# A change to a kernel

A Trainium2 kernel in raw Bass. Each change is traced through the code before it is run; then its result is given, and at the end why.

## The inputs

From the reference program:

~~~python
D_MODEL = 1024
BATCH = 1
SEQ = 256
DEPTH = 2
CTX_LEN = 256
GRID_W = 64
HEAD_DIM = 64
SSM_WIDTH = 512
SSM_GROUP = 16
SSM_GROUPS = SSM_WIDTH // SSM_GROUP
SSM_STATE = 64
DT_MIN = 0.001
DT_MAX = 0.1
GQA_HEADS = 8
GQA_KV_HEADS = 2
GQA_WIDTH = GQA_HEADS * HEAD_DIM
GQA_KV_WIDTH = GQA_KV_HEADS * HEAD_DIM
NA_HEADS = 8
NA_WIDTH = NA_HEADS * HEAD_DIM
NA_WIN_H = 8
NA_WIN_W = 16
Q_BLOCK = 128
ROPE_BASE = 10000.0
N_BRANCH = 3
IN_WIDTHS = (SSM_WIDTH, GQA_WIDTH, GQA_KV_WIDTH, GQA_KV_WIDTH, NA_WIDTH, NA_WIDTH, NA_WIDTH, N_BRANCH * D_MODEL)
IN_WIDTH = sum(IN_WIDTHS)
N_EXPERTS = 16
N_EXPERT_GROUPS = 4
EXPERTS_PER_GROUP = N_EXPERTS // N_EXPERT_GROUPS
TOP_K = 2
EXPERT_FF = 512
NORM_EPS = 1e-6
kernel_name = "hybrid_s5_gqa_natten_moe_dit"
~~~

The reference program's inputs, by name, type and shape:

~~~text
x: float32 [1, 256, 1024]
c: float32 [1, 1024]
ctx: float32 [1, 256, 1024]
c_ctx: float32 [1024]
w_mod: float32 [2, 1024, 6144]
b_mod: float32 [2, 6144]
norm1_g: float32 [2, 1024]
norm2_g: float32 [2, 1024]
w_in: float32 [2, 1024, 5888]
ssm_lam_re: float32 [2, 2, 32, 64]
ssm_lam_im: float32 [2, 2, 32, 64]
ssm_log_dt: float32 [2, 2, 32]
ssm_b_re: float32 [2, 2, 32, 64, 16]
ssm_b_im: float32 [2, 2, 32, 64, 16]
ssm_c_re: float32 [2, 2, 32, 16, 64]
ssm_c_im: float32 [2, 2, 32, 16, 64]
ssm_d: float32 [2, 512]
ssm_w_glu: float32 [2, 512, 512]
gqa_q_norm_g: float32 [2, 64]
gqa_k_norm_g: float32 [2, 64]
na_rpb: float32 [2, 8, 15, 31]
w_branch: float32 [2, 3, 512, 1024]
w_out: float32 [2, 1024, 1024]
router_w: float32 [1024, 16]
router_b: float32 [16]
moe_w_gate: float32 [2, 16, 1024, 512]
moe_w_up: float32 [2, 16, 1024, 512]
moe_w_down: float32 [2, 16, 512, 1024]
final_norm_g: float32 [1024]
~~~

## The kernel

This version passes the check below. Parts that the changes do not touch are left out, as marked.

~~~python
import math
from contextlib import ExitStack
import numpy as np
import concourse.bass as bass
from concourse import mybir
F32 = mybir.dt.float32
ALU = mybir.AluOpType
ACT = mybir.ActivationFunctionType
AX = mybir.AxisListType
P = 128
D = 1024
KD = D // P
CTX, LAT = 256, 256
NTOK = CTX + LAT
LAYERS = 2
# ... lines 16 to 32 left out
NEXP, EGRP = 16, 4
EXP_GROUPS = NEXP // EGRP
KF = 4
EPS = 1e-6
FAR = 1e30
ROUND = 12582912.0
SLOT = 2048
RING = 6
# ... lines 41 to 47 stand in the diff
        return 1, NEXP // SHELVES
    return e % SHELVES, e // SHELVES
ON_RING = sum(shelf(e)[0] == 0 for e in range(NEXP))
def columns(*sizes):
    at, out = 0, {}
    for name, n in sizes:
        out[name] = slice(at, at + n)
        at += n
    return out, at
MISC, N_MISC = columns(("bmod", 48), ("n1", KD), ("n2", KD), ("qg", 1), ("kg", 1))
SSM, N_SSM = columns(("lre", NGRP), ("lim", NGRP), ("ldt", NGRP), ("bre", NGRP * GRP), ("bim", NGRP * GRP),
                     ("cre", NGRP * GRP), ("cim", NGRP * GRP))
# ... lines 60 to 66 stand in the diff
PI_BELOW = 3.1415925
R_FIRST, R_SECOND, R_PICK, R_NONE = 20, 21, 22, 23
R_ROW, R_PART = 1, 4
BANKS = 4
def attention_pairs(layer):
    return [(br, i, q0, CTX if q0 < CTX else NTOK)
            for br in range(2) for i in range(KW) for q0 in range(0 if layer == 0 else CTX, NTOK, P)]
# ... lines 74 to 105 left out
    for job in fill[:IN_LOOP]:
# ... lines 107 to 110 left out
        for job in in_loop(fill, q):
# ... lines 112 to 122 left out
def slot_tables(l):
    steps = slot_steps(l)
    last = {name: i for i, (_, names) in enumerate(steps) for name in names}
    at = {name: i for i, name in enumerate(dict.fromkeys(n for _, names in steps for n in names))}
    order, done, release = list(at), 0, {}
    for i, (job, names) in enumerate(steps):
# ... lines 129 to 172 left out
AT, RELEASE = zip(*(slot_tables(l) for l in range(LAYERS)))
# ... lines 174 to 176 left out
class Link:
    def __init__(self, eng, sem):
        self.eng, self.sem, self.n = eng, sem, 0
    def __call__(self, ins, more=0):
        self.n += 1
        ins.then_inc(self.sem, 1)
        self.eng.wait_ge(self.sem, self.n + more)
def spread(ap, axis, n):
    v = ap.unsqueeze(axis)
    shape = list(v.shape)
    shape[axis] = n
    return v.broadcast_to(shape)
def backbone(nc, xT, wpack, misc, ssm, dskip, rpb, const, outT):
    ctx = ExitStack()
    with ctx:
        def sb(name, shape):
            return ctx.enter_context(nc.sbuf_tensor(name, shape, F32))
        def sem(name):
            return ctx.enter_context(nc.semaphore(name))
        def sems(name, n):
            return [sem(f"{name}{i}") for i in range(n)]
# ... lines 198 to 204 left out
        con = sb("con", [P, N_CON])
# ... lines 206 to 212 left out
        mods = sb("mods", [P, LAYERS, 6, KD, 2])
# ... lines 214 to 223 left out
        tab = ctx.enter_context(nc.sbuf_tensor("tab", [P, NEXP + 1], mybir.dt.int32))
# ... lines 225 to 227 left out
        def cut(start, shape, parts=P):
            n = int(np.prod(shape))
            assert start + n <= ARENA, (start, shape)
            v = arena[0:parts, start:start + n]
            if len(shape) > 1:
                names = "abcd"[:len(shape)]
                v = v.rearrange(f"p ({' '.join(names)}) -> p {' '.join(names)}", **dict(zip(names, shape)))
            return v, start + n
# ... lines 236 to 268 left out
        prod, a6 = cut(a6, [2, NTOK])
        z, a6 = cut(a6, [KW, NTOK])
        rt, a7 = cut(0, [24, NTOK // P, NEXP])
        hot, hot_too, hot_next = (rt.rearrange("p k t e -> p (k t e)")[:, k * 64:(k + 4) * 64]
                                  .rearrange("p (t s) -> p t s", s=BS) for k in (8, 12, 16))
        hrow, a7 = cut(a7, [D], parts=BS)
        hsT, a7 = cut(a7, [KD, BS])
# ... lines 276 to 284 stand in the diff
        rest_of = [[arena[:, third + k * SLOT:third + (k + 1) * SLOT] for k in (1, 2, 3, 0)] for l in range(LAYERS)]
        rest_of[0] += [flat(h)[:, k * SLOT:(k + 1) * SLOT] for k in range(2)]
        rest_of[1] = [h[:, :, 0:CTX], x[:, :, 0:CTX]] + rest_of[1]
        N_EARLY = [0, 2]
        N_READY = [3, RING]
        pair_rows = [[twin[t][:, j * D:(j + 1) * D] for t in range(NTOK // P)] for j in range(2)]
# ... lines 291 to 296 stand in the diff
        first_bank = [y_bank, tile_ps[:, 2, :]]
        const_in = sem("const_in")
        slot_in = sems("slot_in", RING)
        slot_used = sem("slot_used")
        tile_full, tile_free = sems("tile_full", BANKS), sems("tile_free", BANKS)
        turn_full, turn_free = sems("turn_full", 2), sems("turn_free", 2)
        out_full, out_free = sems("out_full", 2), sems("out_free", 2)
        dve_link, act_link, pool_link = sem("dve_link"), sem("act_link"), sem("pool_link")
        csil_zero, csil_done, mod_done = sem("csil_zero"), sem("csil_done"), sem("mod_done")
        sq_done, hx_done, h_done, h_odd = sem("sq_done"), sem("hx_done"), sem("h_done"), sem("h_odd")
        ssm_in = sem("ssm_in")
        u_out, ug_in, y_out, y_in = sem("u_out"), sem("ug_in"), sem("y_out"), sem("y_in")
        wm_done, carried = sem("wm_done"), sem("carried")
        trig_in, trig_out = sem("trig_in"), sem("trig_out")
        cp_other = sem("cp_other")
        pow_done, cp_done, zd_done, tm_in = sem("pow_done"), sem("cp_done"), sem("zd_done"), sem("tm_in")
        qsq_done, qnorm_done, rope_done = sem("qsq_done"), sem("qnorm_done"), sem("rope_done")
        bias_in = sem("bias_in")
        max_done, inv_done, prob_done = sem("max_done"), sem("inv_done"), sem("prob_done")
        gelu_done, glu_done, mix_done = sem("gelu_done"), sem("glu_done"), sem("mix_done")
        re_done, chosen, route_done = sem("re_done"), sem("chosen"), sem("route_done")
        twin_in, rest_in = sems("twin_in", RING), sems("rest_in", RING)
        spread_out, filled, hot_done = sem("spread_out"), sem("filled"), sem("hot_done")
        first_full, first_done = sem("first_full"), sem("first_done")
        per_block = lambda name: [sem(f"{name}_{l}") for l in range(LAYERS)]
        hrow_in, hrow_ready = per_block("hrow_in"), per_block("hrow_ready")
        turned_in, hsT_done = per_block("turned_in"), per_block("hsT_done")
# ... lines 324 to 329 stand in the diff
        fin_done, stored = sem("fin_done"), sem("stored")
        def c(name):
            return con[:, CON[name]]
        def s_(name):
            return sm[:, SSM[name]]
        def bank(job):
            return tile_ps[:, JOB[job] % BANKS, :]
        def wait_full(eng, job, beyond=0):
            n = JOB[job]
            eng.wait_ge(tile_full[n % BANKS], n // BANKS + 1 + beyond)
        def wait_taken(eng, job, beyond=0):
            n = JOB[job]
            eng.wait_ge(tile_free[n % BANKS], n // BANKS + 1 + beyond)
        def wait_bank(pe, job, beyond=0):
            n = JOB[job]
            if n >= BANKS:
                pe.wait_ge(tile_free[n % BANKS], n // BANKS + beyond)
        def full(job, ins):
            ins.then_inc(tile_full[JOB[job] % BANKS], 1)
# ... lines 349 to 354 left out
        def before(eng, e):
            return eng.value_load(tab[0:1, e:e + 1], min_val=min(e, 1) * e, max_val=MAXBLK - 1)
        def shelf_slots(l, e):
            return (ring_slots, twin, rest_of[l])[shelf(e)[0]]
        def shelf_in(l, e, n):
            on, turn = shelf(e)
            if on == 0:
                return slot_in[n], 16 * (loads_before(l, n) + static_loads(l, n) + turn + 1)
            per_layer = sum(shelf(k)[0] == on for k in range(NEXP))
            return (twin_in, rest_in)[on - 1][n], 16 * (l * per_layer + turn + 1)
# ... lines 365 to 369 left out
        sq_before = [0, KD, 2 * KD, (2 + NTOK // P) * KD, (3 + NTOK // P) * KD]
# ... lines 371 to 373 left out
        def _(sp):
            sp.dma_start(con[:], const_dram).then_inc(const_in, 16)
            sp.dma_start(mis[:], misc.rearrange("l p n -> p l n")).then_inc(const_in, 16)
            sp.dma_start(x[:], xT.rearrange("(k p) n -> p k n", p=P)).then_inc(const_in, 16)
            def load(dst, arrived, n):
                src = wpack[n].rearrange("p (k n) -> p k n", k=dst.shape[1]) if len(dst.shape) == 3 else wpack[n] if isinstance(n, int) else wpack[bass.ds(n, 1)].rearrange("a p n -> (a p) n")
                sp.dma_start(dst, src).then_inc(arrived, 16)
            for l in range(LAYERS):
                first, n_static, base = FIRST[l], N_STATIC[l], USED[l]
                if l:
                    sp.wait_ge(down_full[l - 1], before(sp, NEXP - SHELVES) * 2)
                for n in range(RING):
                    load(ring[:, n, :], slot_in[n], first + n)
                with sp.Fori(1, n_static // RING) as i:
                    for n in range(RING):
                        sp.wait_ge(slot_used, (i - 1) * RING + (base + n + 1))
                        load(ring[:, n, :], slot_in[n], i * RING + (first + n))
                for n in range(n_static // RING * RING, n_static):
                    sp.wait_ge(slot_used, base + n - RING + 1)
                    load(ring[:, n % RING, :], slot_in[n % RING], first + n)
                for o in range(2):
                    sp.wait_ge(out_free[o], (l + 1) * KW)
                sp.wait_ge(glu_done, (l + 1) * KW)
# ... lines 397 to 400 left out
                for n in range(RING):
                    held = (n_static - 1 - n) // RING * RING + n
                    sp.wait_ge(slot_used, base + held + 1)
                    load(ring[:, n, :], slot_in[n], first + n_static + n)
                wait_full(sp, (l, "wo", KD - 1))
                for n in range(N_EARLY[l], N_READY[l]):
                    load(rest_of[l][n], rest_in[n], first + n_static + 2 * RING + n)
                if N_READY[l] < RING:
                    sp.wait_ge(spread_out, 16 * n_spread[l])
                    sp.wait_ge(hrow_ready[l], 2)
                    for n in range(N_READY[l], RING):
                        load(rest_of[l][n], rest_in[n], first + n_static + 2 * RING + n)
                sp.wait_ge(route_done, l + 1)
                for e in range(SHELVES, NEXP):
# ... lines 415 to 423 stand in the diff
                sp.dma_start(outT[m * P:(m + 1) * P, :], h[:, m, CTX:]).then_inc(stored, 16)
            sp.wait_ge(stored, 16 * KD)
        @block.tensor
        def _(pe):
            def mm(out, lhsT, rhs, start=True, stop=True):
                return nc.tensor.matmul(out, lhsT, rhs, start=start, stop=stop)
            def slot(l, name, parts=KD):
# ... lines 431 to 447 left out
            def mean_square(job, total, nn, c0):
                wait_bank(pe, job)
                for k in range(KD):
                    pe.wait_ge(sq_done, sq_before[nn] + k + 1)
# ... lines 452 to 456 left out
                wait_bank(pe, total)
                wait_taken(pe, job)
                full(total, mm(bank(total)[:, c0:], c("model_mean"), qsq[:, c0:]))
            def warm(n):
                for _ in range(n):
                    mm(out_ps[:, 0, :], c("ident"), con[:, 0:512])
# ... lines 463 to 483 left out
            def projection(job, c0):
# ... lines 485 to 489 left out
                elif kind == "va":
                    w = slot(l, ("kv", 0))
                    for t in range(NTOK // P):
                        product(job, [(h[:, k, t * P:(t + 1) * P], w[:, k, P:]) for k in range(KD)],
                                bank(job)[:, t * P:(t + 1) * P], t == 0, t == NTOK // P - 1)
                else:
                    for n in range(2):
# ... lines 497 to 502 stand in the diff
                c0 = 0 if l == 0 else CTX
                if l:
                    warm(5)
                else:
                    mean_square((0, "ms1"), (0, "ms1_sum"), 0, 0)
# ... lines 508 to 679 left out
                tiles = range(c0 // P, NTOK // P)
# ... lines 681 to 697 left out
                blocks = len(tiles) + 1
                pick = rt[:, R_PICK:R_NONE + 1].rearrange("p k t e -> p (k t) e")[:, tiles[0]:tiles[0] + blocks]
                out = bank(job)[:, 0:blocks * NEXP]
                mm(out, c("before"), pick, True, False)
                for n in range(len(tiles)):
# ... lines 703 to 712 stand in the diff
                                                  c("ident")[0:BS, 0:BS])
                    return ins
                def turn_hidden(half):
                    for f in (0, 1):
                        ins = nc.tensor.transpose(hid_bank[half][:, f * BS:(f + 1) * BS],
                                                  hid[:, (2 * half + f) * P:(2 * half + f + 1) * P],
                                                  c("ident")[0:BS, 0:BS])
                    ins.then_inc(turned_hid[l], 1)
                def arrived(e, n):
                    pe.wait_ge(*shelf_in(l, e, n))
                    slot = shelf_slots(l, e)[n]
                    return slot if len(slot.shape) == 3 else slot.rearrange("p (k n) -> p k n", k=KD if n < 4 else 2)
                def gate_up(e, r, half):
                    wg, wu = (arrived(e, half * 2 + n) for n in range(2))
                    for k in range(KD):
                        if half == 1 and k == KD - 1:
                            pe.wait_ge(hrow_ready[l], r * 2 + 2)
                        g = mm(gu_bank[half][BS:P], hsT[:, k], wg[:, k], k == 0, k == KD - 1)
                        if half == 1 and k == KD - 1:
                            pe.wait_ge(hid_done[l], r * 2 + 1)
                        u = mm(gu_bank[half][0:BS], hsT[:, k], wu[:, k], k == 0, k == KD - 1)
                    g.then_inc(gu_full[l], 1)
                    u.then_inc(gu_full[l], 1)
                def down(e, r, half):
                    wd = arrived(e, 4 + half)
                    pe.wait_ge(hidT_done[l], r * 2 + (half + 1))
                    for f in range(2):
                        for n in range(2):
                            if (half, f, n) == (0, 1, 1):
                                pe.wait_ge(hid_done[l], r * 2 + 2)
                            ins = mm(y_bank[n * BS:(n + 1) * BS], hidT[:, 2 * half + f],
                                     wd[:, f, n * 512:(n + 1) * 512], half + f == 0, half + f == 2)
                            if half + f == 2:
                                ins.then_inc(down_full[l], 1)
                for r in range(2):
                    pe.wait_ge(hot_done, 2 * l + r + 1)
# ... lines 749 to 754 left out
                turn_rows(range(KD)).then_inc(turned_in[l], 1)
                now = 0
                for e in range(NEXP):
                    after = before(pe, e + 1)
                    with pe.Fori(now, after) as r:
                        pe.wait_ge(hsT_done[l], r + 1)
# ... lines 761 to 764 left out
                        pe.wait_ge(y_taken[l], r + 1)
                        down(e, r, 0)
                        turn_hidden(1)
                        turn_rows(range(4, KD)).then_inc(turned_in[l], 1)
                        down(e, r, 1)
                    now = after
                warm(13)
                job = (l + 1, "ms1")
                def tile_mean_square(n):
                    t = slice(tiles[n] * P, (tiles[n] + 1) * P)
                    for k in range(KD):
                        pe.wait_ge(sq_done, sq_before[2 * l + 2] + n * KD + k + 1)
# ... lines 777 to 779 left out
                for n, t in enumerate(tiles):
                    at = l * NTOK // P + n
                    pe.wait_ge(pair_sum, at + 1)
                    if n >= 2:
                        pe.wait_ge(moe_done, (l * NTOK // P + n - 1) * KD)
# ... lines 785 to 792 left out
        def _(act):
            A = nc.scalar.activation
            link = Link(act, act_link)
            def copy(job, out, src):
                wait_full(act, job)
                free(job, nc.scalar.copy(out, src))
            def squares(nn, c0, ready):
                for k in range(KD):
                    ready(k)
                    A(h[:, k, c0:], x[:, k, c0:], ACT.Square).then_inc(sq_done, 1)
# ... lines 803 to 833 left out
            def time_steps(l):
                act.wait_ge(ssm_in, 32 * (l + 1))
                A(t8[:, 0], s_("ldt"), ACT.Exp).then_inc(trig_out, 1)
            def trigonometry(l):
                act.wait_ge(trig_in, 2 * l + 1)
                A(t8[:, 1], t8[:, 1], ACT.Exp).then_inc(trig_out, 1)
                act.wait_ge(trig_in, 2 * l + 2)
                A(t8[:, 4], t8[:, 2], ACT.Sin).then_inc(trig_out, 1)
                A(t8[:, 5], t8[:, 2], ACT.Sin, scale=0.5).then_inc(trig_out, 1)
# ... lines 843 to 849 left out
            def head_squares(l, m, c0):
# ... lines 851 to 854 left out
                        wait_taken(act, (l, "qa", i))
                    wait_taken(act, (l, "ka"))
                else:
                    wait_full(act, (l, "qk_ms", m - 1))
                A(qsq[:, t:], src, ACT.Square).then_inc(qsq_done, 1)
# ... lines 860 to 865 stand in the diff
            A(csil[:, :, 0:2], c("c").rearrange("p (k s) -> p k s", s=2), ACT.Silu).then_inc(csil_done, 1)
            for l in range(LAYERS):
                c0 = 0 if l == 0 else CTX
                if l:
                    load_ssm(l)
                    root((l, "ms1"), 0)
# ... lines 872 to 936 left out
                for n in range(len(us) + LAG + 2):
# ... lines 938 to 961 left out
                    if B >= 0 and us[B][2] == NTOK - P:
# ... lines 963 to 965 left out
                        nc.scalar.copy(bo[1 + br][:, i, c0:], out_ps[:, O % 2, c0:]).then_inc(out_free[O % 2], 1)
# ... lines 967 to 973 left out
                for n, (kind, *at) in enumerate(order):
# ... lines 975 to 982 left out
                    free(job, A(sig[:, n % 2, c0:], bank(job)[:, c0:], ACT.Sigmoid))
                squares(2 * l + 1, c0, lambda k: wait_taken(act, (l, "wo", k)))
                root((l, "ms2_sum"), c0)
                modulate(2 * l + 1, 1, c0)
                wait_taken(act, (l, "rt_sum"))
                A(rt[:, 3, c0 // P:], rt[:, 2, c0 // P:], ACT.Exp).then_inc(re_done, 1)
# ... lines 989 to 994 stand in the diff
                act.wait_ge(turned_in[l], 1)
                nc.scalar.copy(hrow[:, 512:D], first_bank[1][BS:P]).then_inc(hrow_ready[l], 1)
                act.wait_ge(route_done, l + 1)
                act.wait_ge(filled, 32)
                with act.Fori(0, before(act, NEXP)) as r:
                    for half in range(2):
                        act.wait_ge(gu_full[l], r * 4 + (2 * half + 2))
                        A(hid[:, half * 256:(half + 1) * 256], gu_bank[half][BS:P], ACT.Silu).then_inc(sg_done[l], 1)
                    for half in range(2):
                        act.wait_ge(turned_hid[l], r * 2 + (half + 1))
                        nc.scalar.copy(hidT[:, 2 * half:2 * half + 2].rearrange("p k n -> p (k n)"), hid_bank[half])\
                            .then_inc(hidT_done[l], 1)
                    act.wait_ge(rows_out[l], r * 32 + 32)
                    act.wait_ge(down_full[l], r * 2 + 2)
                    nc.scalar.copy(ysb, y_bank).then_inc(y_taken[l], 1)
                    act.wait_ge(y_taken[l], r + 2)
                    for n in range(2):
                        act.dma_start(sorted_out[bass.ds(r * BS, BS)][:, n * 512:(n + 1) * 512],
                                      ysb[n * BS:(n + 1) * BS]).then_inc(rows_out[l], 16)
                def tile_squares(n):
                    t = slice(c0 + n * P, c0 + (n + 1) * P)
                    for k in range(KD):
                        act.wait_ge(moe_done, (l * NTOK // P + n) * KD + k + 1)
                        A(h[:, k, t], x[:, k, t], ACT.Square).then_inc(sq_done, 1)
                for n, t in enumerate(range(c0 // P, NTOK // P)):
                    act.wait_ge(rows_in[t], 32 * (l + 1 if t >= CTX // P else 1))
                    nc.scalar.mul(pair_rows[0][t], pair_rows[0][t], rt[:, R_PART, t, 0:1]).then_inc(half_sum, 1)
# ... lines 1022 to 1037 left out
        def _(dve):
            link = Link(dve, dve_link)
            TT, TS, STT, CP = dve.tensor_tensor, dve.tensor_scalar, dve.scalar_tensor_tensor, dve.tensor_copy
            def angles(l):
# ... lines 1042 to 1051 left out
                TS(th, th, PI_BELOW, -PI_BELOW, ALU.min, ALU.max).then_inc(trig_in, 1)
# ... lines 1053 to 1130 left out
            def readout_rows(l, q):
# ... lines 1132 to 1137 left out
                CP(zs[:, :, 0:(STEP - 1) * GRP], back[:, :, 0:(STEP - 1) * GRP]).then_inc(zd_done, 1)
# ... lines 1139 to 1150 left out
            def readout_part(q):
# ... lines 1152 to 1159 left out
                TT(out, out, tmp, ALU.subtract).then_inc(cp_other, 1)
# ... lines 1161 to 1177 left out
            def rms(nn, job, total, c0):
                wait_full(dve, job)
                free(job, CP(qsq[:, c0:], bank(job)[:, c0:]))
                wait_taken(dve, total)
# ... lines 1182 to 1188 left out
            def route(l, c0):
                t0 = c0 // P
                T = NTOK // P - t0
                R = lambda k, n=NEXP: rt[:, k, t0:, 0:n]
                col = lambda k: rt[:, k, t0:, 0:1]
                def wide(v, n):
                    return v.broadcast_to([P, T, n])
                TG = T * EXP_GROUPS
                flat = lambda k, n: rt.rearrange("p k t e -> p (k t e)")[:, k * 64:k * 64 + n]
                both = lambda k, n=NEXP: rt[:, k:k + 2, t0:, 0:n]
                ones = rt[:, 0, 0, :]
# ... lines 1200 to 1207 stand in the diff
                job = (l, "rt_sum")
                logits = bank(job)[:, t0 * NEXP:(NTOK // P) * NEXP].rearrange("p (t e) -> p t e", e=NEXP)
                wait_full(dve, job)
                link(dve.tensor_reduce(col(1), logits, AX.X, ALU.max))
                free(job, TT(R(2), logits, wide(col(1), NEXP), ALU.subtract))
# ... lines 1213 to 1220 left out
                earlier = spread(c("earlier").rearrange("p (e f) -> p e f", e=EGRP), 1, TG)
# ... lines 1222 to 1235 left out
                STT(R(R_PICK), R(16), 1.5, R(1), ALU.is_lt, ALU.mult).then_inc(chosen, 1)
# ... lines 1237 to 1240 left out
                per_pair = lambda k: spread(R(k).rearrange("p t e -> p (t e)"), 1, 2)
                link(TT(pair(8), picks, per_pair(6), ALU.mult))
                link(dve.tensor_reduce(both(10, 1), both(8), AX.X, ALU.add))
                link(TT(col(12), col(10), col(11), ALU.add))
                link(dve.reciprocal(col(13), col(12)))
                link(TT(both(R_PART, 1)[:, :, :, 0], both(10, 1)[:, :, :, 0], spread(col(13)[:, :, 0], 1, 2), ALU.mult))
# ... lines 1247 to 1255 stand in the diff
                free(job, STT(R(3), ranks, float(D), spread(base, 1, T), ALU.mult, ALU.add))
# ... lines 1257 to 1264 stand in the diff
                link(TT(hot_too[:, 0:T], slots, wide(col(R_ROW + 1), BS), ALU.is_equal))
                TT(hot[:, 0:T], hot[:, 0:T], hot_too[:, 0:T], ALU.add).then_inc(hot_done, 1)
                dve.wait_ge(hot_done, 2 * l + 1)
# ... lines 1268 to 1273 stand in the diff
                wait_full(dve, job)
                free(job, TT(v, bank(job)[:, 0:8].rearrange("p (t s) -> p t s", s=2),
                             spread(mis[:, l, MISC["bmod"]][:, 4 * n:4 * n + 4], 2, 2), ALU.add))
                for last, which, since in ((MOD1 - 1, 0, 0), (NMOD - 1, 1, MOD1)):
                    if n == last:
                        for i in range(since, n + 1):
# ... lines 1280 to 1284 left out
            for l in range(LAYERS):
# ... lines 1286 to 1332 left out
                for q in range(NQ + 1):
# ... lines 1334 to 1359 left out
                    if q <= KW:
# ... lines 1361 to 1363 left out
                        STT(v[:, t:], v[:, t:], g, qrs[:, t:], ALU.mult, ALU.mult).then_inc(qnorm_done, 1)
                    if q <= KW:
# ... lines 1366 to 1371 left out
                        TT(v[:, CTX:], v[:, CTX:], qrt[:], ALU.add).then_inc(rope_done, 1)
# ... lines 1373 to 1431 left out
                for m in range(KD):
                    job = (l, "wo", m)
                    wait_full(dve, job)
                    for s in segs:
                        t = slice(s * CTX, (s + 1) * CTX)
                        ins = STT(x[:, m, t], bank(job)[:, t], mod[:, 2, m, s:s + 1], x[:, m, t], ALU.mult, ALU.add)
                    free(job, ins)
                for m in range(KD):
                    wait_taken(dve, (l, "wo", m))
# ... lines 1441 to 1446 stand in the diff
                    CP(hsT.rearrange("p k n -> p (k n)"), rows_bank).then_inc(hsT_done[l], 1)
                dve.wait_ge(first_full, 2 * l + 1)
                CP(hrow[:, 0:512], first_bank[0][0:BS]).then_inc(first_done, 1)
                copy_rows_in(0)
                dve.wait_ge(first_full, 2 * l + 2)
                CP(hrow[:, 0:512], first_bank[1][0:BS]).then_inc(hrow_ready[l], 1)
                with dve.Fori(0, before(dve, NEXP)) as r:
                    for half in range(2):
                        dve.wait_ge(sg_done[l], r * 2 + (half + 1))
                        v = hid[:, half * 256:(half + 1) * 256]
                        TT(v, gu_bank[half][0:BS], v, ALU.mult).then_inc(hid_done[l], 1)
                    copy_rows_in(r + 1)
                def add_rows(n):
# ... lines 1460 to 1462 left out
                    for k in range(KD):
                        xt = x[:, k, t * P:(t + 1) * P]
                        STT(xt, (turn_ps, out_ps)[n % 2][:, k // 4, k % 4 * P:(k % 4 + 1) * P],
                            mod[:, 5, k, t * P // CTX:t * P // CTX + 1], xt, ALU.mult, ALU.add).then_inc(moe_done, 1)
# ... lines 1467 to 1474 left out
                dve.wait_ge(moe_done, (l * NTOK // P + T) * KD)
# ... lines 1476 to 1480 left out
        def _(pool):
# ... lines 1482 to 1493 left out
            for l in range(LAYERS):
# ... lines 1495 to 1499 left out
                for q in range(NQ):
# ... lines 1501 to 1511 left out
                    else:
# ... lines 1513 to 1515 left out
                        TT(o1, o1, ctmp, ALU.subtract).then_inc(cp_done, 1)
# ... lines 1517 to 1524 left out
                        pool.tensor_scalar(v, v, smx[:, 2, at:at + 1], None, ALU.mult).then_inc(prob_done, 1)
                if l == 0:
                    for v in (sorted_in, sorted_out):
                        pool.dma_start(v, wpack[0:MAXBLK * BS * D // (P * SLOT)]
                                       .rearrange("n p (a d) -> (n p a) d", d=D)).then_inc(filled, 16)
                c0 = 0 if l == 0 else CTX
# ... lines 1531 to 1536 stand in the diff
                    for n in range(2):
                        wait_taken(pool, (l, "ht", t, n))
                    for j in range(2):
                        pool.indirect_dma_start(sorted_in, bass.IndirectOffsetOnAxis(ap=rows[:, j, t:t + 1], axis=0),
                                                ht[:, t - c0 // P, :], None).then_inc(spread_out, 16)
                pool.wait_ge(spread_out, 16 * n_spread[l])
                n_blocks = before(pool, NEXP)
                with pool.Fori(2, n_blocks + 1) as r:
                    pool.wait_ge(turned_in[l], r)
                    pool.dma_start(hrow, sorted_in[bass.ds(r * BS, BS)]).then_inc(hrow_in[l], 16)
                    pool.wait_ge(hrow_in[l], r * 16 - 16)
                    TT(own[:, 0:1], own[:, 1:2], own[:, 2:3], ALU.add).then_inc(hrow_ready[l], 2)
                pool.wait_ge(rows_out[l], n_blocks * 32 + 32)
# ... lines 1550 to 1555 left out
def constants(c, c_ctx, router_w, router_b, final_norm_g):
# ... lines 1557 to 1565 left out
            rot[a + f, a + n_freq + f] = 1
    out[:, CON["rot"]] = rot
    t = np.arange(LAT)
    inv = np.float32(10000.0) ** (-np.arange(n_freq, dtype=np.float32) / np.float32(n_freq))
    ang = np.stack([(t // GRID_W).astype(np.float32)[:, None] * inv, (t % GRID_W).astype(np.float32)[:, None] * inv])
# ... lines 1571 to 1576 stand in the diff
    out[:, CON["far_cols"]] = np.where((ck >= first) & (ck < first + WIN_W), 0, -FAR)
    rw = np.zeros((P, KD, 32), np.float32)
    rw[:, :, 0:NEXP] = router_w.reshape(KD, P, NEXP).transpose(1, 0, 2)
    out[:, CON["rw"]] = rw.reshape(P, -1)
    for g in range(4):
        out[32 * g:32 * g + NEXP, CON["pick"]] = np.eye(NEXP)
# ... lines 1583 to 1592 left out
def pack_weights(w_mod, w_in, ssm_w_glu, w_branch, w_out, moe_w_gate, moe_w_up, moe_w_down):
# ... lines 1594 to 1604 left out
    slots = []
    for l in range(LAYERS):
        w = w_in[l]
        parts = {"u": by_col(w[:, 0:512][:, by_row]), "qa": by_col(w[:, 512:1024][:, pair]), "kv": by_col(w[:, 1024:1280]),
# ... lines 1609 to 1612 left out
        mods = {of: by_block(w_mod[of]) for of in {name[1] for name in AT[l] if name[0] == "mod"}}
# ... lines 1614 to 1630 left out
def kernel(x, c, ctx, c_ctx, w_mod, b_mod, norm1_g, norm2_g, w_in,
# ... lines 1632 to 1641 left out
    tiles = lambda v: np.asarray(v).reshape(LAYERS, -1, P).transpose(0, 2, 1)
# ... lines 1643 to 1670 left out
~~~

## The check

Each version is built for the chip and then run in the instruction-level simulator with its race detector on. The run must end, and the outputs must be finite and agree with the reference within bounds. A version can fail by a data race, a semaphore race, a deadlock, NaN or inf, wrong values, a read of memory that it has not written, or a refusal by the build. The simulator fills memory that was never written with NaN and refuses most reads of bytes that still belong to an earlier tile. The race detector takes semaphore waits and drains, with what follows from them, as order. Queue order serves between TensorE's matmuls and transposes, except in the row-tile case below; on another engine it does not order a compute instruction's write after an earlier compute instruction's read, whatever the distance. It also counts as data races, when nothing orders them, two engines on one PSUM bank and 32-partition quadrant, reads included; two matmuls from different row tiles of one tiling mode into one bank and quadrant; and two Pool instructions in which different Q7 cores both read or both write the same 16 partitions, the cores being counted from each operand's start partition. A wait on an engine's compute instruction covers its earlier compute instructions. Most reads of SBUF or PSUM bytes last written under another tensor's name are refused, padding included.

## Change 1, to the kernel above

~~~diff
--- before.py
+++ after.py
@@ -41,7 +41,10 @@
 NMOD = 12
 MOD1 = 4
 BS = 64
+BS1 = 32
+ROWS_OF = [BS, BS1]
 MAXBLK = 32
+GU_STEPS, DOWN_STEPS = [4, 1], [2, 1]
 SHELVES = 3
 def shelf(e):
     if e == NEXP - 1:
@@ -60,7 +63,7 @@
 CON, N_CON = columns(("ident", P), ("head_mean", P), ("model_mean", P), ("rot", P), ("cos", LAT), ("sin", LAT),
                      ("iota", BS), ("far_cols", GRID_W), ("rw", KD * 32), ("rb", NEXP), ("fg", KD),
                      ("c", 2 * KD), ("rows", 2), ("before", P), ("thirty", 32), ("eps", 1), ("pick", NEXP),
-                      ("earlier", EGRP * EGRP))
+                      ("earlier", EGRP * EGRP), ("slot", 1))
 TWO_PI_1 = 6.28125
 TWO_PI_2 = float(np.float32(2 * math.pi - TWO_PI_1))
 TWO_PI_3 = 2 * math.pi - TWO_PI_1 - TWO_PI_2
@@ -276,9 +279,22 @@
         hid, a7 = cut(a7, [WID], parts=BS)
         hidT, a7 = cut(a7, [KF, BS])
         ysb, a7 = cut(a7, [WID])
+        flat_rt = rt.rearrange("p k t e -> p (k t e)")
+        at_slot = flat_rt[:, 8 * 64:8 * 64 + 4 * BS1].rearrange("p (j t s) -> p j t s", j=2, t=2)
+        hot1 = flat_rt[:, 10 * 64:10 * 64 + 2 * BS1].rearrange("p (t s) -> p t s", s=BS1)
+        place1 = flat_rt[:, 16 * 64:16 * 64 + 4].rearrange("p (j t) -> p j t", j=2)
+        slot1 = flat_rt[:, 17 * 64:17 * 64 + 1]
+        a8 = 24 * 64
+        hrow1, a8 = cut(a8, [256])
+        hsT1, a8 = cut(a8, [2, P])
+        hid1, a8 = cut(a8, [256], parts=2 * BS1)
+        hidT1, a8 = cut(a8, [2, 2 * BS1])
+        ysb1, a8 = cut(a8, [256])
+        share2, a8 = cut(a8, [2, LAT])
+        share1, a8 = cut(a8, [LAT])
         third = ARENA - 6 * SLOT
         ht, a7 = cut(a7, [NTOK // P, D])
-        assert a7 <= third + SLOT
+        assert a7 <= third + SLOT and a8 <= a7 - NTOK // P * D and a7 - LAT // P * D <= third
         flat = lambda v: v[:].rearrange("p k n -> p (k n)")
         twin = [flat(v) for v in (qa, qn, kn, vn)]
         twin += [arena[:, ARENA - k * SLOT:ARENA - (k - 1) * SLOT] for k in (2, 1)]
@@ -291,6 +307,8 @@
         tile_ps = ctx.enter_context(nc.psum_tensor("tile_ps", [P, BANKS, 512], F32))
         turn_ps = ctx.enter_context(nc.psum_tensor("turn_ps", [P, 2, 512], F32))
         out_ps = ctx.enter_context(nc.psum_tensor("out_ps", [P, 2, 512], F32))
+        place_rows, part_rows, place_diag, part_diag = (h[:, k:k + 2, CTX:] for k in range(0, KD, 2))
+        sum_bank = [turn_ps[:, 0, :], turn_ps[:, 1, :], out_ps[:, 0, :], out_ps[:, 1, :]]
         gu_bank = [tile_ps[:, 0, 0:256], turn_ps[:, 0, 0:256]]
         hid_bank = [tile_ps[:, 2, 0:2 * BS], turn_ps[:, 1, 0:2 * BS]]
         rows_bank, y_bank = tile_ps[:, 1, :], tile_ps[:, 3, :]
@@ -324,6 +342,9 @@
         gu_full, sg_done, hid_done = per_block("gu_full"), per_block("sg_done"), per_block("hid_done")
         turned_hid, hidT_done = per_block("turned_hid"), per_block("hidT_done")
         down_full, y_taken, rows_out = per_block("down_full"), per_block("y_taken"), per_block("rows_out")
+        row_full, place_step, share_step = sem("row_full"), sem("place_step"), sem("share_step")
+        share_done, sum_done = sem("share_done"), sem("sum_done")
+        diag_done, spread_full, rows_built = sem("diag_done"), sem("spread_full"), sem("rows_built")
         rows_in = sems("rows_in", NTOK // P)
         half_sum, pair_sum, turned_sum, moe_done = (
             sem("half_sum"), sem("pair_sum"), sem("turned_sum"), sem("moe_done"))
@@ -415,9 +436,9 @@
                     last = before(sp, e - 1 if e == NEXP - 1 else e - SHELVES + 1)
                     for n in range(RING):
                         if n == 0:
-                            sp.wait_ge(gu_full[l], last * 4)
+                            sp.wait_ge(gu_full[l], last * GU_STEPS[l])
                         if n == 4:
-                            sp.wait_ge(down_full[l], last * 2)
+                            sp.wait_ge(down_full[l], last * DOWN_STEPS[l])
                         load(shelf_slots(l, e)[n], shelf_in(l, e, n)[0], first + n_static + e * RING + n)
             for m in range(KD):
                 sp.wait_ge(fin_done, m + 1)
@@ -497,6 +518,83 @@
                         w = slot(l, ("vn", n))
                         product(job, [(h[:, k, m * P:(m + 1) * P], w[:, k, :]) for k in range(KD)],
                                 bank(job)[:, n * 256:(n + 1) * 256], n == 0, n == 1)
+            def experts_on_chip(l):
+                gu, hid_turned, y = tile_ps[:, 0, 0:256], tile_ps[:, 2, 0:4 * BS1], tile_ps[:, 3, 0:256]
+                rows_out_of, rows_turned = tile_ps[:, 1, 0:256], tile_ps[:, 1, 256:512]
+                group = lambda q: slice(q * BS1, (q + 1) * BS1)
+                def arrived(e, n):
+                    pe.wait_ge(*shelf_in(l, e, n))
+                    slot = shelf_slots(l, e)[n]
+                    return slot if len(slot.shape) == 3 else slot.rearrange("p (k n) -> p k n", k=KD if n < 4 else 2)
+                def pick_rows(r):
+                    pe.wait_ge(hot_done, 2 + r + 1)
+                    for t in range(2):
+                        for q in range(4):
+                            ins = mm(rows_out_of[group(q)], hot1[:, t, :], ht[:, t, q * 256:(q + 1) * 256], t == 0, t == 1)
+                    ins.then_inc(row_full, 1)
+                def turn_rows(r):
+                    pe.wait_ge(hrow_ready[l], r + 1)
+                    for h2 in range(2):
+                        ins = nc.tensor.transpose(rows_turned[:, h2 * P:(h2 + 1) * P], hrow1[:, h2 * P:(h2 + 1) * P],
+                                                  c("ident"))
+                    ins.then_inc(turned_in[l], 1)
+                def gate_up(e, r):
+                    slots = [arrived(e, n) for n in (1, 3, 0, 2)]
+                    pe.wait_ge(hsT_done[l], r + 1)
+                    for k in range(KD):
+                        for q in range(4):
+                            ins = mm(gu[group(q)], hsT1[:, k % 2, group(k // 2)], slots[q][:, k], k == 0, k == KD - 1)
+                    ins.then_inc(gu_full[l], 1)
+                def turn_hidden(r):
+                    pe.wait_ge(rows_built, 2)
+                    pe.wait_ge(hid_done[l], r + 1)
+                    for f in range(2):
+                        ins = nc.tensor.transpose(hid_turned[:, f * 2 * BS1:(f + 1) * 2 * BS1],
+                                                  hid1[:, f * P:(f + 1) * P], c("ident")[0:2 * BS1, 0:2 * BS1])
+                    ins.then_inc(turned_hid[l], 1)
+                def add_to_tokens(r):
+                    pe.wait_ge(y_taken[l], r + 2)
+                    pe.wait_ge(share_done, r + 2)
+                    for h2 in range(2):
+                        for q in range(4):
+                            ins = mm(sum_bank[q][:, h2 * 256:(h2 + 1) * 256], ysb1[group(q), h2 * P:(h2 + 1) * P],
+                                     share1[group(q)], False, True)
+                    ins.then_inc(sum_done, 1)
+                def down(e, r):
+                    slots = [arrived(e, 4 + half) for half in range(2)]
+                    pe.wait_ge(hidT_done[l], r + 1)
+                    for half in range(2):
+                        for f in range(2):
+                            for n in range(4):
+                                ins = mm(y[group(n)], hidT1[:, f, group(half)], slots[half][:, f, n * 256:(n + 1) * 256],
+                                         half + f == 0, half + f == 2)
+                    ins.then_inc(down_full[l], 1)
+                pick_rows(0)
+                turn_rows(0)
+                pick_rows(1)
+                for n, v in enumerate((place_diag, part_diag)):
+                    pe.wait_ge(diag_done, n + 1)
+                    mm(tile_ps[:, 2 + n, :], c("model_mean"), v).then_inc(spread_full, 1)
+                now = 0
+                for e in range(NEXP):
+                    after = before(pe, e + 1)
+                    with pe.Fori(now, after) as r:
+                        gate_up(e, r)
+                        turn_rows(r + 1)
+                        pick_rows(r + 2)
+                        turn_hidden(r)
+                        add_to_tokens(r - 1)
+                        down(e, r)
+                    now = after
+                add_to_tokens(now - 1)
+                job = (l + 1, "ms1")
+                pe.wait_ge(hrow_ready[l], now + 2)
+                pe.wait_ge(hsT_done[l], now + 1)
+                wait_bank(pe, job)
+                for k in range(KD):
+                    pe.wait_ge(sq_done, sq_before[2 * l + 2] + k + 1)
+                    ins = mm(bank(job)[:, CTX:], c("model_mean"), h[:, k, CTX:], k == 0, k == KD - 1)
+                full(job, ins)
             pe.wait_ge(const_in, 48)
             pe.wait_ge(csil_done, 1)
             for l in range(LAYERS):
@@ -703,10 +801,18 @@
                     after = blocks - 1 - n
                     ins = mm(out[:, (n + 1) * NEXP:], c("model_mean"), spread(pick[:, n], 1, after), False, n == len(tiles) - 1)
                 full(job, ins)
-                warm(3)
+                if l == 0:
+                    warm(3)
+                else:
+                    pe.wait_ge(y_taken[l], 1)
+                    for to in sum_bank:
+                        mm(to, ysb1[:, 0:P], con[:, 0:512])
                 for j in [(l, "rank")] + [(l, "ht", t, n) for t in tiles for n in range(2)]:
                     wait_taken(pe, j)
                 pe.wait_ge(route_done, l + 1)
+                if l:
+                    experts_on_chip(l)
+                    break
                 def turn_rows(ks):
                     for k in ks:
                         ins = nc.tensor.transpose(rows_bank[:, k * BS:(k + 1) * BS], hrow[:, k * P:(k + 1) * P],
@@ -860,6 +966,26 @@
             def load_ssm(l):
                 act.dma_start(sm, ssm[l]).then_inc(ssm_in, 16)
                 act.dma_start(dsk.rearrange("p a b -> p (a b)"), dskip[l]).then_inc(ssm_in, 16)
+            def experts_on_chip(l):
+                def copy_rows_in(r):
+                    act.wait_ge(row_full, r + 1)
+                    nc.scalar.copy(hrow1, tile_ps[:, 1, 0:256]).then_inc(hrow_ready[l], 1)
+                copy_rows_in(0)
+                copy_rows_in(1)
+                for n, v in enumerate((place_rows, part_rows)):
+                    act.wait_ge(spread_full, n + 1)
+                    nc.scalar.mul(v, tile_ps[:, 2 + n, :].rearrange("p (j n) -> p j n", j=2), float(D)).then_inc(rows_built, 1)
+                with act.Fori(0, before(act, NEXP)) as r:
+                    act.wait_ge(gu_full[l], r + 1)
+                    A(hid1, tile_ps[2 * BS1:P, 0, 0:256], ACT.Silu).then_inc(sg_done[l], 1)
+                    copy_rows_in(r + 2)
+                    act.wait_ge(turned_hid[l], r + 1)
+                    nc.scalar.copy(hidT1.rearrange("p f n -> p (f n)"), tile_ps[:, 2, 0:4 * BS1]).then_inc(hidT_done[l], 1)
+                    act.wait_ge(down_full[l], r + 1)
+                    nc.scalar.copy(ysb1, tile_ps[:, 3, 0:256]).then_inc(y_taken[l], 1)
+                for k in range(KD):
+                    act.wait_ge(moe_done, l * NTOK // P * KD + k + 1)
+                    A(h[:, k, CTX:], x[:, k, CTX:], ACT.Square).then_inc(sq_done, 1)
             load_ssm(0)
             act.wait_ge(const_in, 48)
             act.wait_ge(csil_zero, 1)
@@ -989,6 +1115,9 @@
                 for t in range(c0 // P, NTOK // P):
                     for n in range(2):
                         copy((l, "ht", t, n), ht[:, t - c0 // P, n * 512:(n + 1) * 512], bank((l, "ht", t, n)))
+                if l:
+                    experts_on_chip(l)
+                    break
                 act.wait_ge(first_full, 2 * l + 1)
                 nc.scalar.copy(hrow[:, 512:D], first_bank[0][BS:P]).then_inc(first_done, 1)
                 act.wait_ge(first_full, 2 * l + 2)
@@ -1200,8 +1329,10 @@
                 link(dve.memset(ones, 1.0))
                 link(dve.memset(rt[:, R_NONE, 0], 0.0))
                 link(dve.memset(tab[:, 0:1], 0))
-                dve.memset(rt[:, 0, 1], 0.0).then_inc(rows_out[l], 32)
-                dve.memset(rt[:, 0, 2], 0.0).then_inc(y_taken[l], 1)
+                bs = ROWS_OF[l]
+                if l == 0:
+                    dve.memset(rt[:, 0, 1], 0.0).then_inc(rows_out[l], 32)
+                    dve.memset(rt[:, 0, 2], 0.0).then_inc(y_taken[l], 1)
                 job = (l, "rt")
                 wait_full(dve, job)
                 free(job, CP(qsq[:, c0:], bank(job)[:, c0:]))
@@ -1247,9 +1378,9 @@
                 job = (l, "rank")
                 wait_full(dve, job)
                 n_rows, total, base = rt[:, 14, 0, :], rt[:, 15, 0, :], rt[:, 17, 0, :]
-                link(TS(n_rows, bank(job)[:, T * NEXP:(T + 1) * NEXP], float(D), (BS - 1) / 2, ALU.mult, ALU.add))
-                link(TS(n_rows, n_rows, ROUND * BS, None, ALU.add))
-                link(TS(n_rows, n_rows, ROUND * BS, float(BS), ALU.subtract, ALU.max))
+                link(TS(n_rows, bank(job)[:, T * NEXP:(T + 1) * NEXP], float(D), (bs - 1) / 2, ALU.mult, ALU.add))
+                link(TS(n_rows, n_rows, ROUND * bs, None, ALU.add))
+                link(TS(n_rows, n_rows, ROUND * bs, float(bs), ALU.subtract, ALU.max))
                 link(dve.tensor_tensor_scan(total, ones, n_rows, 0.0, ALU.mult, ALU.add))
                 link(TT(base, total, n_rows, ALU.subtract))
                 ranks = bank(job)[:, 0:T * NEXP].rearrange("p (t e) -> p t e", e=NEXP)
@@ -1257,8 +1388,12 @@
                 wait_taken(dve, job)
                 link(TT(pair(12), picks, per_pair(3), ALU.mult))
                 link(dve.tensor_reduce(both(R_ROW, 1), both(12), AX.X, ALU.add))
+                if l:
+                    CP(place1, rt[:, R_ROW:R_ROW + 2, t0:, 0]).then_inc(place_step, 1)
+                    TS(tab[:, 1:NEXP + 1], total, 1.0 / bs, None, ALU.mult).then_inc(route_done, 1)
+                    return
                 link(CP(rows[:, :, t0:], rt[:, R_ROW:R_ROW + 2, t0:, 0]))
-                TS(tab[:, 1:NEXP + 1], total, 1.0 / BS, None, ALU.mult).then_inc(route_done, 1)
+                TS(tab[:, 1:NEXP + 1], total, 1.0 / bs, None, ALU.mult).then_inc(route_done, 1)
                 dve.wait_ge(route_done, l + 1)
                 slots = spread(c("iota"), 1, T)
                 TT(hot[:, 0:T], slots, wide(col(R_ROW), BS), ALU.is_equal)
@@ -1268,6 +1403,49 @@
                 STT(hot_next[:, 0:T], slots, float(BS), wide(col(R_ROW), BS), ALU.add, ALU.is_equal)
                 link(STT(hot_too[:, 0:T], slots, float(BS), wide(col(R_ROW + 1), BS), ALU.add, ALU.is_equal))
                 TT(hot_next[:, 0:T], hot_next[:, 0:T], hot_too[:, 0:T], ALU.add).then_inc(hot_done, 1)
+            def experts_on_chip(l):
+                def mark_rows(r):
+                    dve.wait_ge(place_step, 2 * r + 1)
+                    TT(at_slot, spread(spread(c("iota")[:, 0:BS1], 1, 2), 1, 2), spread(place1, 3, BS1), ALU.is_equal)\
+                        .then_inc(place_step, 1)
+                def join_marks(r):
+                    dve.wait_ge(place_step, 2 * r + 2)
+                    TT(hot1, at_slot[:, 0], at_slot[:, 1], ALU.add).then_inc(hot_done, 1)
+                    TS(place1, place1, float(BS1), None, ALU.subtract).then_inc(place_step, 1)
+                def turned(r):
+                    dve.wait_ge(turned_in[l], r + 1)
+                    CP(hsT1.rearrange("p a n -> p (a n)"), tile_ps[:, 1, 256:512]).then_inc(hsT_done[l], 1)
+                CP(slot1, c("slot")).then_inc(share_step, 1)
+                mark_rows(0)
+                join_marks(0)
+                mark_rows(1)
+                dve.wait_ge(row_full, 1)
+                join_marks(1)
+                turned(0)
+                mark_rows(2)
+                dve.wait_ge(row_full, 2)
+                join_marks(2)
+                dve.wait_ge(rows_built, 2)
+                with dve.Fori(0, before(dve, NEXP)) as r:
+                    dve.wait_ge(sg_done[l], r + 1)
+                    TT(hid1, tile_ps[0:2 * BS1, 0, 0:256], hid1, ALU.mult).then_inc(hid_done[l], 1)
+                    turned(r + 1)
+                    mark_rows(r + 3)
+                    dve.wait_ge(share_step, 2 * r + 1)
+                    STT(share2, place_rows, slot1, part_rows, ALU.is_equal, ALU.mult).then_inc(share_step, 1)
+                    dve.wait_ge(row_full, r + 3)
+                    join_marks(r + 3)
+                    dve.wait_ge(share_step, 2 * r + 2)
+                    dve.wait_ge(sum_done, r + 1)
+                    TT(share1, share2[:, 0], share2[:, 1], ALU.add).then_inc(share_done, 1)
+                    TS(slot1, slot1, float(BS1), None, ALU.add).then_inc(share_step, 1)
+                now = before(dve, NEXP)
+                dve.wait_ge(sum_done, now + 1)
+                for k in range(KD):
+                    xt = x[:, k, CTX:]
+                    STT(xt, sum_bank[k // 2][:, k % 2 * 256:(k % 2 + 1) * 256], mods[:, l, 5, k, 1:2], xt, ALU.mult, ALU.add)\
+                        .then_inc(moe_done, 1)
+                dve.wait_ge(moe_done, l * NTOK // P * KD + KD)
             def modulation_block(l, n):
                 job = (l, "mc", n)
                 v = mods[:, l].rearrange("p a k s -> p (a k) s")[:, 4 * n:4 * n + 4]
@@ -1441,6 +1619,9 @@
                 rms(2 * l + 1, (l, "ms2"), (l, "ms2_sum"), c0)
                 normalise(2 * l + 1, c0)
                 route(l, c0)
+                if l:
+                    experts_on_chip(l)
+                    break
                 T = (NTOK - c0) // P
                 def copy_rows_in(r):
                     dve.wait_ge(turned_in[l], r + 1)
@@ -1531,6 +1712,18 @@
                 tiles = range(c0 // P, NTOK // P)
                 if l == 0:
                     modulate_odd(1, 1)
+                if l:
+                    wait_full(pool, (l, "wo", KD - 1))
+                    pool.memset(ysb1, 0.0).then_inc(y_taken[l], 1)
+                    pool.memset(share1, 0.0).then_inc(share_done, 1)
+                    for t in tiles:
+                        for n in range(2):
+                            wait_full(pool, (l, "ht", t, n))
+                    pool.wait_ge(route_done, l + 1)
+                    for k, v in ((R_ROW, place_diag), (R_PART, part_diag)):
+                        TT(v.rearrange("p j (t n) -> p j t n", t=2), spread(spread(c("ident"), 1, 2), 1, 2),
+                           rt[:, k:k + 2, c0 // P:, 0:1].broadcast_to([P, 2, 2, P]), ALU.mult).then_inc(diag_done, 1)
+                    break
                 pool.wait_ge(filled, 32)
                 pool.wait_ge(route_done, l + 1)
                 for t in tiles:
@@ -1571,6 +1764,7 @@
     by_channel = np.tile(np.repeat(ang[:, :, None, :], 2, 2).transpose(0, 2, 3, 1).reshape(HD, LAT), (2, 1))
     out[:, CON["cos"]], out[:, CON["sin"]] = np.cos(by_channel), np.sin(by_channel)
     out[:, CON["iota"]] = np.arange(BS)
+    out[:, CON["slot"]] = np.arange(P)[:, None] % BS1
     cq = np.arange(P)[:, None] % GRID_W
     ck = np.arange(GRID_W)[None]
     first = np.clip(cq - WIN_W // 2, 0, GRID_W - WIN_W)
~~~

### Trace

1. Hunks in order.
 - Constants: `BS1 = 32`, `ROWS_OF`, `GU_STEPS`, `DOWN_STEPS`; a `con` column `slot`.
 - Arena: `at_slot`, `hot1`, `place1`, `slot1` inside `rt`; `hrow1` to `share1` from 24*64; a longer assert.
 - PSUM: `sum_bank` names four banks of `turn_ps` and `out_ps`; four views lie in `h[:, :, CTX:]`.
 - Semaphores: eight new ones.
 - SP: thresholds scaled per layer.
 - PE: `experts_on_chip` on tile_ps banks 0 to 3 and `sum_bank`; zeroing matmuls for layer 1.
 - ACT: `experts_on_chip`, with bank 1 to `hrow1`, bank 0 to `hid1`, bank 2 to `hidT1`, bank 3 to `ysb1`.
 - DVE: layer-1 exit from `route`; `experts_on_chip`, with bank 1 to `hsT1`.
 - Pool: memsets of `ysb1` and `share1`, two diagonal products, `break`.
 - Host: fills `slot`.

2. Space. The new cuts end at 1536 + 256 + 256 + 256 + 128 + 256 + 512 + 256 = 3456. With `WID` 512 (implied by `hid[:, half*256...]` over two halves), the old ones give 1536 + 1024 + 512 + 512 + 256 + 512 = 4352 before `ht`, and 8448 after it. So `a8 <= a7 - 4096` reads 3456 <= 4352. The last clause, 8448 - 2048 <= third, equals the old clause 8448 <= third + 2048. The assert holds whenever the old one did.

3. Inside `rt`: `at_slot` is 512:640, `hot1` 640:704, `place1` 1024:1028, `slot1` 1088. `slot1` overlays `base` (row 17), which is read by the linked chain before `route` returns. `total` is row 15, read by the `tab` write, and no new write touches it. `R_PART` rows 4 and 5, read by Pool, lie at 256:384, untouched. No clash here.

4. Row and column tiling. `gu[group(q)]` writes 32 partitions from 0, 32, 64, 96 with K = 128: column tiles of one row tile, one bank, disjoint quadrants, which the Trainium skill's PSUM page permits. `add_to_tokens` uses K = 32 operands at partition 32q, thus four row tiles, but each q has its own bank `sum_bank[q]`, so row tiles never share a bank. Start is False there; `mm(to, ysb1[:, 0:P], con[:, 0:512])` with start True first sets all 512 columns to zero times constants, after `y_taken[l] >= 1` from Pool's memset. The accumulation is seeded properly.

5. Share counts. Pool's memset gives `share_done` 1. Trip r = 0: `add_to_tokens(-1)` waits `y_taken >= 1`, `share_done >= 1` and raises `sum_done` to 1. DVE trip 0 waits `sum_done >= 1`, writes `share1`, giving 2. PE trip 1 waits `y_taken >= 2`, `share_done >= 2`: met by trip 0. The last call, `add_to_tokens(now - 1)`, raises `sum_done` to now + 1, which DVE awaits. Balanced, and each value of these counters has one ordered producer.

6. `place_step`: `mark_rows(r)` waits 2r+1 and makes 2r+2; `join_marks(r)` waits 2r+2 and its second instruction makes 2r+3. That second one covers the join's read of `at_slot`, so the next mark's write is ordered. `hot1` rewrites wait `row_full`. `share_step` works the same way. No fault.

7. Banks 0, 2, 3. Bank 0: ACT reads partitions 64:128, then DVE reads 0:64 after `sg_done`; `gate_up(r+1)` follows `turn_hidden(r)`, which waited on `hid_done` r+1. Bank 2: `turn_hidden` waits `rows_built >= 2` after the spread copies; later trips follow `down(r)`, which waited on `hidT_done`. Bank 3: `down(r+1)` follows `add_to_tokens(r)`, waiting `y_taken >= r+2`. Each is closed by its own wait.

8. Bank 1 holds two users: `rows_out_of` in columns 0:256 (PE writes, ACT reads) and `rows_turned` in 256:512 (PE writes, DVE reads). Both span all four quadrants. Is every PE write ordered after DVE's `turned` read?

9. Prologue. PE: `pick_rows(0)`, `turn_rows(0)`, `pick_rows(1)`. `hot_done` stands at 2 after layer 0, since `route` increments it twice there and returns early in layer 1. `pick_rows(1)` waits `hot_done >= 4`. DVE: `join_marks(0)` makes 3, `mark_rows(1)`, `wait row_full >= 1`, `join_marks(1)` makes 4, then `turned(0)` waits `turned_in >= 1` and reads `tile_ps[:, 1, 256:512]`.

10. So the value 4 that frees `pick_rows(1)` comes before `turned(0)` in DVE's own order. `turn_rows(0)` raises `turned_in` to 1, freeing the DVE read, and the next PE instruction writes bank 1 with its only wait already met or satisfiable. The first PE wait on `hsT_done` is in `gate_up(0)`, after `pick_rows(1)`. In the other direction, `turned(0)` waits only `turned_in >= 1`, which precedes `pick_rows(1)`. Nothing orders them.

11. Could another wait order them? `turn_rows(0)` waits `hrow_ready >= 1`, from ACT's copy; that involves no DVE read. ACT's `copy_rows_in(1)` waits `row_full >= 2`, so it too can read bank 1 beside DVE's read.

12. Loop, trip r. PE does `turn_rows(r + 1)` then `pick_rows(r + 2)`, which waits `hot_done >= r + 5`. That value comes from `join_marks(r + 2)`: before the loop for r = 0, in trip r - 1 otherwise. DVE's `turned(r + 1)` is in trip r, later. For r = 0: `hot_done` 5 from `join_marks(2)`, the read `turned(1)` afterwards. Middle trip r = 5: value 10 from DVE trip 4, the read `turned(6)` in trip 5. The overlap recurs every trip, the last included.

13. Disjoint columns do not help: the PSUM page makes the collision one of bank and quadrant, and the check says so too. `pick_rows` writes all four 32-partition groups and `turned` reads all 128 partitions.

14. Remaining places. `turn_rows(r + 2)` rewriting 256:512 follows `gate_up(r + 1)`, which waits `hsT_done >= r + 2`; closed. `hrow1` rewritten by `copy_rows_in(r + 2)` waits `row_full` r+3, after `turn_rows(r + 1)` on PE; closed. `hsT1` rewritten by `turned(r + 1)` needs `turned_in`, issued after `gate_up(r)`; closed. Operand kinds are legal: Pool touches only SBUF, `TT(hid1, ...)` has one PSUM input, and partition starts are multiples of 32. Ordering of Pool's early memsets against older arena users rests on left-out lines.

15. Weighing: counts balance, so no deadlock shows, and no build refusal was found. The unordered PE write and DVE read of bank 1, first at `pick_rows(1)` against `turned(0)`, exists on every schedule. The forecast is a data race in the form of a PSUM bank conflict.

Verdict before the run: it fails with a data race (chance of passing: 6 in 100).

### Result

The version failed with a data race.

~~~text
PsumBankConflict: PSUM bank conflict (core 0): DVE READ(tile_ps) and the earlier PE WRITE(tile_ps) both use PSUM bank 1, partitions 0-31, and nothing orders them: the earlier instruction is PE instruction #4531 and engine DVE is only synchronized with PE instructions through #4526.
Prior Instruction I-6929 :  PE Matmult out=[dt.float32@tile_ps_set+512:[[2048, 32], [1, 256]]] in=[dt.float32@arena_set+5376:[[18944, 128], [1, 256]], dt.float32@arena_set+672:[[18944, 128], [1, 32]]] start_tensor_calc=False stop_tensor_calc=True tile_size=(128, 32) tile_position=(0, 0) 
Current Instruction I-12781 : DVE TensorCopy wait:S[turned_in_1]>=1 out=[dt.float32@arena_set+1792:[[18944, 128], [1, 256]]] in=[dt.float32@tile_ps_set+768:[[2048, 128], [1, 256]]]  update:S[hsT_done_1]++1
~~~

## Trying a fix

Step 10 found it: PE #4531 is the t = 1, q = 0 matmul of `pick_rows(1)`, and the DVE copy is `turned(0)`, ordered only through #4526, `turn_rows(0)`. A wait on `hsT_done[l]` inside `pick_rows` mends the prologue and the loop.

~~~diff
--- before.py
+++ after.py
@@ -529,4 +529,5 @@
                 def pick_rows(r):
                     pe.wait_ge(hot_done, 2 + r + 1)
+                    pe.wait_ge(hsT_done[l], r)
                     for t in range(2):
                         for q in range(4):
~~~

`pick_rows(r)` now follows `turned(r - 1)`, and ACT's `copy_rows_in(r)` follows through `row_full`. In trip r, `pick_rows(r + 2)` needs `hsT_done` r + 2 from `turned(r + 1)`, which needs only `turn_rows(r + 1)` and `sg_done`, both earlier, so no cycle forms. For r = 0 the wait is vacuous. No count or space changes. The remaining risk is a second fault, likely at left-out users of the arena or PSUM. Chance of passing: 82 in 100.

The patched version stopped with an error in the simulator.

~~~text
RuntimeError: I-7015: start=False matmul into turn_ps outside an open accumulation group in that PSUM bank (none started, already stopped, or the data belongs to another group): missing start=True?
~~~

### A second try, on top of the first

The first fault is likely gone: the run stopped on another one that it had hidden, with no bank conflict named. I-7015, a `start=False` matmul into `turn_ps`, fits `add_to_tokens`, the printed accumulation into `sum_bank`. The zeroing `mm(to, ysb1[:, 0:P], con[:, 0:512])` takes the defaults `start=True, stop=True`, so each bank's group is already closed when the first add arrives. The adds pass `False, True` as well, so mending the zeroing alone would leave the group closed again before the `h2 = 1` half. Each bank needs one group: opened by the zeroing, left open by every add, and stopped by the `h2 = 1` matmul of `add_to_tokens(now - 1)`, after which DVE reads. The printed `rank` job likewise accumulates column subranges in one group and stops on its last matmul.

~~~diff
--- before.py
+++ after.py
@@ -554,5 +554,5 @@
                                                   hid1[:, f * P:(f + 1) * P], c("ident")[0:2 * BS1, 0:2 * BS1])
                     ins.then_inc(turned_hid[l], 1)
-                def add_to_tokens(r):
+                def add_to_tokens(r, last=False):
                     pe.wait_ge(y_taken[l], r + 2)
                     pe.wait_ge(share_done, r + 2)
@@ -560,5 +560,5 @@
                         for q in range(4):
                             ins = mm(sum_bank[q][:, h2 * 256:(h2 + 1) * 256], ysb1[group(q), h2 * P:(h2 + 1) * P],
-                                     share1[group(q)], False, True)
+                                     share1[group(q)], False, last and h2 == 1)
                     ins.then_inc(sum_done, 1)
                 def down(e, r):
@@ -588,5 +588,5 @@
                         down(e, r)
                     now = after
-                add_to_tokens(now - 1)
+                add_to_tokens(now - 1, True)
                 job = (l + 1, "ms1")
                 pe.wait_ge(hrow_ready[l], now + 2)
@@ -808,5 +808,5 @@
                     pe.wait_ge(y_taken[l], 1)
                     for to in sum_bank:
-                        mm(to, ysb1[:, 0:P], con[:, 0:512])
+                        mm(to, ysb1[:, 0:P], con[:, 0:512], True, False)
                 for j in [(l, "rank")] + [(l, "ht", t, n) for t in tiles for n in range(2)]:
                     wait_taken(pe, j)
~~~

The zeroing opens all 512 columns of each bank, the loop adds inside that group, and the last call closes it once per bank, ahead of the `sum_done` count that DVE awaits. No printed instruction in between writes `turn_ps` or `out_ps` in layer 1, and no count changes. The zeroing precedes the 32-row adds through `turned_in` and `hsT_done`. A further hidden fault in values or in left-out lines remains possible. Chance of passing: 82 in 100.

The patched version passed the check.

The pass confirms both edits together on the check; the patched version was not run on a chip. The `hsT_done` wait cures the bank fault, giving up `pick_rows(r + 2)` running beside `turned(r + 1)`, and PE's later work in the trip queues behind it. The four stop-flag edits only satisfy the simulator's group rule: the zeroing and the sums stay as they were. No run shows whether the zeroing edit alone would fail.

## Why change 1 failed

The deciding rule is the check's, and the Trainium skill's PSUM page agrees: two engines on one bank and quadrant must be ordered, even at disjoint columns. Before the change `rows_bank` had bank 1 to itself in the expert loop, with DVE its only reader. The PSUM page measures a matmul against a VectorE read as an error with mostly wrong data, so on a chip the read can return wrong values whenever the two overlap in time; this version was not run on one.

The second fault has another rule: the simulator takes a `start=False` matmul, issued as this kernel's `mm` issues it, only inside a group that is open in its bank. The hardware's bits know no such close. The page finds the last-matmul flag without observable effect, and the bits stay set until the next first matmul over that bank and quadrant.

The trace in hindsight. The forecast was right. Steps 9 and 10 decided it: `hot_done` 4 comes from `join_marks(1)`, issued ahead of `turned(0)`.

Step 4 looked at the zeroing's start flag and not at its stop flag. Its "The accumulation is seeded properly" does not hold in the simulator, where the default `stop=True` had closed the group; the first try's run stopped there. Step 15 therefore listed only one fault.

Step 2 guessed `WID` 512; the message's 5376 = 4352 + 1024 supports its total. The 672 confirms step 3's `hot1` at 640. Step 14's doubt about Pool's early memsets rested on left-out lines; the patched version leaves those memsets as they were and passes, so the check finds no fault in them.

The loop overlap of step 12 and the ACT read beside DVE's in step 11 were not reported, the run having stopped at the prologue. The patched version has neither: `pick_rows` waits on `hsT_done`, and ACT's copy follows through `row_full`.

To carry over. When two producer-consumer pairs share a PSUM bank and a 32-partition quadrant, even in disjoint columns, check that each PE write is ordered against the other pair's reader, and that two readers on different engines are ordered against each other, in the prologue as well as in the loop. For a sum spread over many matmuls, check the stop flags as well as the start flags.
